# A change to a kernel

A Trainium2 kernel in raw Bass. Each change is traced through the code before it is run; then its result is given, and at the end why.

## The inputs

From the reference program:

~~~python
D_MODEL = 1024
BATCH = 1
SEQ = 256
DEPTH = 2
N_HEADS = 16
HEAD_DIM = D_MODEL // N_HEADS
N_MIXERS = 2
GRID_W = 64
NA_ROWS = 8
NA_COLS = 16
DIL_GROUPS = ((128, 1), (512, 4), (2048, 16))
N_GROUPS = len(DIL_GROUPS)
BAND_BLOCK = 128
D_FF = -(-8 * D_MODEL // (3 * 256)) * 256
RMS_EPS = 1e-6
NEG_INF = -1e30
N_A_LAYERS = (DEPTH + 1) // 2
N_B_LAYERS = DEPTH // 2
MEM_LEN = 256
EPS = 1e-6
N_NORMS = 8
D_FF_2 = 2816
RW_HEADS = 8
RW_HEAD_DIM = 64
RW_WIDTH = RW_HEADS * RW_HEAD_DIM
RW_DECAY_RANK = 64
RW_AAA_RANK = 64
RW_GATE_RANK = 128
RW_LN_EPS = 64e-5
RW_SIZES = (RW_WIDTH, RW_WIDTH, RW_WIDTH, RW_DECAY_RANK, RW_AAA_RANK, RW_GATE_RANK)
RW_IN = 3 * RW_WIDTH + RW_DECAY_RANK + RW_AAA_RANK + RW_GATE_RANK
RT_HEADS = 4
RT_KEY_DIM = 128
RT_VAL_DIM = 128
RT_WIDTH = RT_HEADS * RT_VAL_DIM
RT_CHUNK = 128
RT_ROPE_BASE = 10000.0
RT_SIZES = (RT_HEADS * RT_KEY_DIM, RT_HEADS * RT_KEY_DIM, RT_WIDTH, RT_WIDTH)
RT_IN = 2 * RT_HEADS * RT_KEY_DIM + 2 * RT_WIDTH
def setup_inputs(seed=0):
    out = dict(first_inputs(seed))
    for name, value in second_inputs(seed + 1).items():
        if name != "x":
            out[name + "_2"] = value
    return out
def setup_inputs(seed=0):
    import zlib
    import numpy as np
    out = dict(_drawn_inputs(seed))
    spreads = {}
    factors = {'mem_norm_g_2': 3.376,
     'rw_w2_2': 3.726,
     'rw_a0_2': 3.626,
     'rw_k_k_2': 2.827,
     'rw_ln_g_2': 6.831,
     'rw_ln_b_2': 6.542,
     'rt_gn_g_2': 6.495,
     'rt_gn_b_2': 6.355,
     'dsa_q_norm_g_2': 6.546,
     'dsa_kv_norm_g_2': 8.0,
     'sc_conv_b_2': 55.553}
    for name, (base, spread) in spreads.items():
        noise = np.random.default_rng([zlib.crc32(name.encode()), seed]).standard_normal(out[name].shape)
        drawn = base * np.exp(spread * noise) if base else spread * noise
        out[name] = __import__('jax').numpy.asarray(drawn.astype(out[name].dtype))
    for name, factor in factors.items():
        out[name] = (out[name] * factor).astype(out[name].dtype)
    return out
~~~

## The kernel

This version passes the check below. Parts that the changes do not touch are left out, as marked.

~~~python
from contextlib import ExitStack
import numpy as np
import concourse.bass as bass
from concourse import mybir
P = 128
D = 1024
T = 256
KT = D // P
FF = 2816
FT = FF // P
CHUNK = 2048
HEADS, HD = 16, 64
# ... lines 13 to 19 left out
STAGES = (
    ("na", 0), ("ffn", 0), ("dil", 0), ("ffn", 1),
# ... lines 22 to 24 left out
VECS = [(f"{s}{i}_pre", KT) for s, i in STAGES] + [
# ... lines 26 to 54 left out
def proj_chunks(kind):
    return {"na": 12, "ffn": FT, "dil": 36, "rwrt": 15, "xa": 6, "dsa": 9}[kind]
def out_tiles(kind):
    return {"na": 8, "ffn": FT, "dil": 8, "rwrt": 8, "xa": 4, "dsa": 8}[kind]
def n_chunks(stages):
    return sum(proj_chunks(k) + out_tiles(k) // 2 for k, _ in stages)
def build_program(nc, stages, wstream, xin, xtok, memin, memtok, vecs_d, gains_d, consts_d, rpb, small, out):
    NCH = n_chunks(stages)
    with ExitStack() as ctx:
        def sb(name, shape, dt=F32):
            return ctx.enter_context(nc.sbuf_tensor(name, shape, dt))
# ... lines 66 to 70 left out
        NORM = {"sq": 2, "hi": KT, "lo": KT, "mv": 1, "rs": 1, "bc": 1, "rb": 1}
        attn = lambda units, groups, H=1: {**{n: units for n in ("s", "sm", "pn", "pt", "pts", "pv")}, "p": H * units,
                                           "od": groups}
        ADDS = {"ffn": {n: FT for n in ("th", "a", "m", "hi2", "lo2")}, "na": {**attn(16, 8, 2), "oh": 8},
                "dil": {**attn(32, 8), "oh": 8}, "xa": {**attn(4, 4, 2), "oh": 4}, "dsa": attn(8, 8, 2), "rwrt": {}}
        base, count = {}, {}
        def shares(tag, group, adds):
            for n, by in adds.items():
                base[tag, n] = (f"{group}_{n}", count.get((group, n), 0))
                count[group, n] = base[tag, n][1] + by
        for s_, (kind_, _) in enumerate(stages):
            shares(f"s{s_}pre", "pre", {**NORM, "x": 4 if s_ else 0, "tr": KT if s_ else 0})
            shares(f"s{s_}", "ffn" if kind_ == "ffn" else "attn", ADDS[kind_])
            if kind_ == "xa":
                shares(f"s{s_}m", "mem", {"ld": 32, "sq": 2, "mv": 1, "rs": 1, "bc": 1, "rb": 1, "hi": KT, "lo": KT})
            shares(f"s{s_}post", "post", {"g": 16, "ob": 3, "sq": 4, "mv": 2, "rs": 2})
        shares("end", "pre", {"x": 4})
        def sg(tag, n):
            return sem(base[tag, n][0] if (tag, n) in base else f"{tag}_{n}")
# ... lines 90 to 92 left out
        xh = sb("xh", [P, KT, T], F32R)
        xl = sb("xl", [P, KT, T], F32R)
        raw = sb("raw", [P, 3, CHUNK])
        whi = sb("whi", [P, 3, CHUNK], F32R)
        wlo = sb("wlo", [P, 3, CHUNK], F32R)
# ... lines 98 to 118 left out
        pj = [ctx.enter_context(nc.psum_tensor(f"pj{i}", [P, 512], F32)) for i in range(3)]
# ... lines 120 to 142 left out
        w_lo = sem("w_lo")
        w_used = sem("w_used")
        pj_free = sem("pj_free")
# ... lines 146 to 170 left out
        def mm3(o, slot, b, k_hi, k_lo, first, last, inc=None):
            wh = whi[:, slot, b * P:(b + 1) * P]
            wl = wlo[:, slot, b * P:(b + 1) * P]
            nc.tensor.matmul(o, wh, k_hi, start=first, stop=False, skip_group_check=True)
            nc.tensor.matmul(o, wh, k_lo, start=False, stop=False, skip_group_check=True)
            return nc.tensor.matmul(o, wl, k_hi, start=False, stop=last, skip_group_check=True)
        def mm3t(o, wh, wl, k_hi, k_lo, first, last):
            nc.tensor.matmul(o, k_hi, wh, start=first, stop=False, skip_group_check=True)
            nc.tensor.matmul(o, k_lo, wh, start=False, stop=False, skip_group_check=True)
            return nc.tensor.matmul(o, k_hi, wl, start=False, stop=last, skip_group_check=True)
# ... lines 181 to 183 left out
        def tile_fm(bank, half, slot, hs=xh, ls=xl, off=0, lofs=0):
            first_of = split_tag.pop() if split_tag else None
            for k in range(KT):
                if first_of:
                    nc.tensor.wait_ge(*at(first_of, "lo", k + 1))
                last = mm3(bank[:, half * T:(half + 1) * T], slot, half * KT + k, hs[:, off + k, :], ls[:, lofs + k, :],
                           k == 0, k == KT - 1)
                if mid_tile and half == 1 and k == KT // 2:
                    mid_tile.pop()()
            return last
        def pair_tm(bank, slot, hs=xh, ls=xl, off=0, lofs=0):
            for t in range(2):
                tt = slice(t * P, (t + 1) * P)
                for k in range(KT):
                    wk = slice(k * T, (k + 1) * T)
                    last = mm3t(bank[:, t * T:(t + 1) * T], whi[:, slot, wk], wlo[:, slot, wk],
                                hs[:, off + k, tt], ls[:, lofs + k, tt], k == 0, k == KT - 1)
                    if mid_tile and t == 1 and k == KT // 2:
                        mid_tile.pop()()
            return last
        def few_tm(bank, half, slot, n):
            for t in range(2):
                tt = slice(t * P, (t + 1) * P)
                for k in range(KT):
                    wk = slice((half * KT + k) * P, (half * KT + k) * P + n)
                    last = mm3t(bank[:, half * T + t * P:half * T + t * P + n], whi[:, slot, wk], wlo[:, slot, wk],
                                xh[:, k, tt], xl[:, k, tt], k == 0, k == KT - 1)
# ... lines 211 to 216 left out
        def rsqrt(dve, y, x, n, tmp, tmi):
# ... lines 218 to 220 left out
            for _ in range(3):
# ... lines 222 to 224 left out
        def act_hi(act, g, gs, it, c):
            if isinstance(g, int) and g + 3 >= NCH:
                return
            act.wait_ge(w_used, g + 1)
            act.wait_ge(w_raw[gs], (it + 2) * 16)
            nc.scalar.activation(whi[:, gs, :], raw[:, gs, :], ACT.Copy).then_inc(w_hi, 1)
        def dve_lo(dve, g, gs):
# ... lines 232 to 234 left out
            nc.vector.tensor_tensor(wlo[:, gs, :], raw[:, gs, :], whi[:, gs, :].bitcast(F32),
                                    ALU.subtract).then_inc(w_lo, 1)
        def first_lo(dve, j):
            dve.wait_ge(w_hi, j + 1)
            nc.vector.tensor_tensor(wlo[:, j, :], raw[:, j, :], whi[:, j, :].bitcast(F32),
                                    ALU.subtract).then_inc(w_lo, 1)
# ... lines 241 to 247 left out
        END = FS - KT * T
        FX = F0[:, END - KT * T:END].rearrange("p (k t) -> p k t", t=T)
# ... lines 250 to 282 left out
        def pre_hi(act, tag, gain, perm, k):
# ... lines 284 to 286 left out
            nc.scalar.activation(xh[:, k, :] if not perm else perm_view(xh[:, k, :]),
# ... lines 288 to 295 left out
        def pre_act(act, tag, gain, perm):
# ... lines 297 to 299 left out
            for k in range(4, KT):
                pre_hi(act, tag, gain, perm, k)
        def pre_lo(dve, tag, gain, perm, k):
# ... lines 303 to 305 left out
            nc.vector.scalar_tensor_tensor(f(xl[:, k, :]), n(x_fm(tag, k)), v(gain, k), f(xh[:, k, :].bitcast(F32)),
# ... lines 307 to 311 left out
        def post_act(act, w, tag):
            for b in range(4):
                if b < 3:
                    act.wait_ge(*at(tag, "ob", b + 1))
                else:
                    act.wait_ge(w_used, w.g + 1)
# ... lines 318 to 320 left out
        def post_dve(dve, w, tag, half, nxt):
            tmp = [Sb[:, 0, :], Sb[:, 1, :], PTb[:, 0, :], PTb[:, 1, :]]
            def scaled(b):
                dve.wait_ge(*at(tag, "sq", b + 1))
                link(dve, nc.vector.scalar_tensor_tensor(tmp[b], acc[b][:, :], half * D ** 0.5,
# ... lines 326 to 352 left out
            if nxt[1]:
# ... lines 354 to 356 left out
                for k in range(6, KT):
                    pre_lo(dve, *nxt, k)
                bcast_dve(dve, nxt[0], rP[:, :], nxt[2])
        def out_pe(pe, w, nk, lo_at, tag, ready, nxt, beside=lambda pe, c: None, fill=lambda pe, n, g=0: None):
            post = tag + "post"
            def last_chunk(g):
                gs, k0 = g % 3, nk - 2
                pe.wait_ge(w_lo, g + 1)
                pe.wait_ge(*at(tag, ready, nk))
                for b in range(4):
                    t, h = divmod(b, 2)
                    for kk in range(2):
                        wk = slice(kk * D + h * 512, kk * D + (h + 1) * 512)
                        x = mm3t(acc[b][:, :], whi[:, gs, wk], wlo[:, gs, wk], AR[:, k0 + kk, t * P:(t + 1) * P],
                                 AR[:, lo_at + k0 + kk, t * P:(t + 1) * P], False, kk == 1)
                    if b == 3:
                        x.then_inc(w_used, 1)
# ... lines 374 to 377 left out
                fill(pe, 3, g + 1)
# ... lines 379 to 382 left out
                fill(pe, 4)
# ... lines 384 to 389 left out
                fill(pe, 4)
            def body(c, g, gs, it, p, ps):
# ... lines 392 to 394 left out
                pe.wait_ge(w_lo, g + 1)
                for kk in range(2):
                    pe.wait_ge(*at(tag, ready, c * 2 + kk + 1))
                    for b in range(4):
                        t, h = divmod(b, 2)
                        tt = slice(t * P, (t + 1) * P)
                        kt = 2 * c + kk
                        wk = slice(kk * D + h * 512, kk * D + (h + 1) * 512)
                        x = mm3t(acc[b][:, :], whi[:, gs, wk], wlo[:, gs, wk], AR[:, kt, tt],
                                 AR[:, lo_at + kt, tt], kt == 0, False)
                x.then_inc(w_used, 1)
# ... lines 406 to 413 left out
        def proj_pe(pe, w, n, tiles):
            def body(c, g, gs, it, p, ps):
                pe.wait_ge(w_lo, g + 1)
                pe.wait_ge(pj_free, p + 1)
                j = c % 3 if isinstance(c, int) else None
                tiles(c, (gs - w.g) % 3, pj[ps], gs).then_inc(w_used, 1)
                if after_chunk:
                    after_chunk.pop(0)()
            chunk_loop(pe, w, n, body, peel=min(n, len(after_chunk)), is_proj=True)
        def slices_pe(pe, w, n=2, fill=lambda pe, n: None):
            tag = split_tag.pop()
            for c in range(n):
                pe.wait_ge(w_lo, w.g + c + 1)
                pe.wait_ge(pj_free, w.p + c + 1)
            for k in range(KT):
                pe.wait_ge(*at(tag, "lo", k + 1))
                for c in range(n):
                    for half in range(2):
                        last = mm3(pj[(w.p + c) % 3][:, half * T:(half + 1) * T], (w.g + c) % 3, half * KT + k,
                                   xh[:, k, :], xl[:, k, :], k == 0 and half == 0, k == KT - 1)
                    if k == KT - 1:
                        last.then_inc(w_used, 1)
                if k < 4:
                    if k == 0:
                        pe.wait_ge(*at(tag, "x", 4))
                    turn_pe(pe, 0, k + 4)
                    turn_pe(pe, 1, k + 4).then_inc(sg(tag, "tr"), 1)
                if k == 3:
                    fill(pe, 5)
            w.g += n
            w.p += n
            bcast_pe(pe, tag, rsc[:, 2:4])
        def score_bank(u, U, i):
            if U["H"] == 1:
                return acc[u % 2]
# ... lines 449 to 455 stand in the diff
                    pe.wait_ge(*at(tag, "sm", u + 1 - back))
                if "ready" in U:
                    pe.wait_ge(pj_free, 3 + U["ready"])
                for i, (lhsT, rhs, c0, n) in enumerate(U["scores"]):
                    b = score_bank(u, U, i)
                    last = nc.tensor.matmul(b[:, c0:c0 + n], lhsT, rhs, start=True, stop=True)
                last.then_inc(sg(tag, "s"), 1)
            def transposes(u, U):
                pe.wait_ge(*at(tag, "pn", u + 1))
                if u >= 2:
                    pe.wait_ge(*at(tag, "pts", u - 1))
                for j in range(U["nk"] // P):
                    last = nc.tensor.transpose(acc[2 + u % 2][:, j * P:(j + 1) * P], Sb[:, u % 2, j * P:(j + 1) * P],
                                               ident)
                last.then_inc(sg(tag, "pt"), 1)
            def values(u, U):
                pe.wait_ge(*at(tag, "pts", u + 1))
                if U["grp"] >= deep:
                    pe.wait_ge(*at(tag, "od", U["per"] * (U["grp"] + 1 - deep)))
                for va, c0, o, first, fin in U["pv"]:
                    last = nc.tensor.matmul(o, va, PTb[:, u % 2, c0:c0 + P], start=first, stop=fin)
# ... lines 477 to 489 stand in the diff
                dve.wait_ge(*at(tag, "s", u + 1))
                if u >= 2:
                    dve.wait_ge(*at(tag, "pt", u - 1))
                H = U["H"]
                S = Sb[:, u % 2, 0:U["nk"]]
                n = U["nk"] // H
                for a in range(H):
                    x = U["soft"][a](S[:, a * n:(a + 1) * n], score_bank(u, U, a)[:, 0:n])
                link(dve, x)
                nc.vector.tensor_reduce(sm[:, H * (u % 2):H * (u % 2) + H], S.rearrange("p (a n) -> p a n", a=H), AXX,
                                        ALU.max, negate=True).then_inc(sg(tag, "sm"), 1)
            def softmax_b(u, U):
                H = U["H"]
                dve.wait_ge(*at(tag, "p", H * (u + 1)))
                n = U["nk"] // H
                r = sm[:, 8 + H * (u % 2):8 + H * (u % 2) + H]
                link(dve, nc.vector.reciprocal(r, sm[:, 4 + H * (u % 2):4 + H * (u % 2) + H]))
                for a in range(H):
                    S = Sb[:, u % 2, a * n:(a + 1) * n]
                    x = nc.vector.tensor_scalar(S, S, r[:, a:a + 1], None, ALU.mult)
                x.then_inc(sg(tag, "pn"), 1)
            softmax_a(u0, units[0])
            softmax_a(u0 + 1, units[1])
            for i, U in enumerate(units):
                if i - 1 not in busy:
                    softmax_b(u0 + i, U)
                if i + 2 < len(units):
                    softmax_a(u0 + i + 2, units[i + 2])
                if i and units[i - 1]["end"]:
                    finish(units[i - 1]["grp"])
                if i in busy and i + 1 < len(units):
                    softmax_b(u0 + i + 1, units[i + 1])
                after(i)
            finish(units[-1]["grp"])
        def attn_act(act, tag, units, u0, finish, after=lambda i: None):
# ... lines 525 to 543 left out
            exps(u0, units[0])
            exps(u0 + 1, units[1])
            for i, U in enumerate(units):
                copy_pt(u0 + i, U)
                if i and units[i - 1]["end"]:
                    fin(u0 + i - 1, units[i - 1])
                if i + 2 < len(units):
                    exps(u0 + i + 2, units[i + 2])
                after(i)
            fin(u0 + len(units) - 1, units[-1])
        def o_pair(grp):
            return (mb, pj[2])[grp % 2]
# ... lines 556 to 575 left out
        def ffn(tag, s, nxt):
            sh = FS - KT * T - 5 * T
# ... lines 578 to 581 left out
            def pe_f(pe, w):
                def tiles(c, j, bank, slot):
                    tile_fm(bank, 0, slot)
                    return tile_fm(bank, 1, slot)
# ... lines 586 to 589 left out
            def dve_f(dve, w):
                def body(c, g, gs, it, p, ps):
                    dve.wait_ge(w_used, g + 1)
                    nc.vector.tensor_tensor(GU.rearrange("p (a t) -> p a t", a=2),
                                            pj[ps][:, :].rearrange("p (a t) -> p a t", a=2),
                                            rP[:, None, :].to_broadcast([P, 2, T]), ALU.mult).then_inc(pj_free, 1)
# ... lines 596 to 609 left out
            def act_f(act, w):
                def body(c, g, gs, it, p, ps):
# ... lines 612 to 615 left out
                    act.wait_ge(pj_free, p + 4)
# ... lines 617 to 632 left out
        def first_keys(w, mt):
            at_ = [0, 0, 0]
            def fill(pe, n, g=0):
                if at_[0] == 0:
                    at_[1:] = g % 3, w.p % 3
                    pe.wait_ge(w_lo, g + 1)
                    pe.wait_ge(pj_free, w.p + 1)
                    pe.wait_ge(*at(mt, "lo", KT))
                for i in range(at_[0], at_[0] + n):
                    half, k = divmod(i, KT)
                    last = mm3(pj[at_[2]][:, half * T:(half + 1) * T], at_[1], i, mem_hi[:, k, :], mem_lo[:, k, :],
                               k == 0, k == KT - 1)
                at_[0] += n
                if at_[0] == 16:
                    last.then_inc(w_used, 1)
            early_keys[mt] = fill
            return fill
        def mem_act(act, mt, c):
# ... lines 651 to 655 left out
            if c == 1:
                for k in range(KT):
                    nc.scalar.activation(mem_hi[:, k, :], mem_raw[:, k, :], ACT.Copy, scale=v("mem_g", k))\
                        .then_inc(sg(mt, "hi"), 1)
        def mem_dve(dve, mt, c):
# ... lines 661 to 666 left out
            if c == 2:
                for k in range(KT):
                    dve.wait_ge(*at(mt, "hi", k + 1))
                    nc.vector.scalar_tensor_tensor(mem_lo[:, k, :], mem_raw[:, k, :], v("mem_g", k),
                                                   mem_hi[:, k, :].bitcast(F32), ALU.mult, ALU.subtract)\
                        .then_inc(sg(mt, "lo"), 1)
        def mem_load(act, mt):
            act.dma_start(mem_tok, memtok).then_inc(sg(mt, "ld"), 16)
            act.dma_start(mem_raw, memin).then_inc(sg(mt, "ld"), 16)
        def mem_pool(gp, mt):
            gp.wait_ge(*at(mt, "mv", 1))
            nc.gpsimd.tensor_tensor(mem_rs, mn[:, 4:6], power[:, 0:2], ALU.pow).then_inc(sg(mt, "rs"), 1)
        def mixer(tag, kind, s, nxt):
            take = arena()
            na = kind == "na"
            ntr = 2 if na else 6
            QBs, KBs, VBs = ([take(ntr, T) for _ in range(2)], [take(ntr, T) for _ in range(2)],
                             [take(ntr, 2, P) for _ in range(2)])
            if na:
                NB = take(4, 2 * 4 * T)
                MK = take(64)
            else:
                DM = take(2, 512)
            one_bank = lambda grp: mb[:, 0:T]
            Mx = lambda n: sem(f"{tag}_{n}")
            hi_f, lo_f = split_out(tag, not na, one_bank)
            NCP = 3 * ntr // 2
# ... lines 694 to 701 stand in the diff
                    us[UP * ps_]["ready"] = p0 + NCP * (ps_ + 1)
                return us
            def na_units(ps_):
                QB, KB, VB = QBs[ps_ % 2], KBs[ps_ % 2], VBs[ps_ % 2]
                heads = (slice(0, 64), slice(64, 128))
                out_ = []
                for hl, t in ((0, 0), (0, 1), (1, 0), (1, 1)):
                    grp, tt, h = 2 * ps_ + hl, slice(t * P, (t + 1) * P), 4 * ps_ + 2 * hl
                    sc = [(QB[rr, hl, tt], KB[rr, hl, :], 0, T) for rr in heads]
                    pv = [(VB[:, hl, j, rr], a * T + j * P, one_bank(grp)[rr, tt], j == 0, j == 1)
                          for j in range(2) for a, rr in enumerate(heads)]
                    soft = [lambda S, ps, b=NB[:, ps_, (4 * t + 2 * hl + a) * T:(4 * t + 2 * hl + a + 1) * T]: nc.vector.scalar_tensor_tensor(
                        S, ps, HD ** -0.5, b, ALU.mult, ALU.add) for a in range(2)]
                    out_.append(dict(scores=sc, pv=pv, nk=2 * T, H=2, soft=soft, grp=grp, per=1, end=t == 1))
                return out_
            def dil_units(ps_):
                QB, KB, VB = QBs[ps_ % 2], KBs[ps_ % 2], VBs[ps_ % 2]
                out_ = []
                for hl, hp_, t in ((a, b, c) for a in range(2) for b in range(2) for c in range(2)):
                    h, grp, b = 4 * ps_ + 2 * hl + hp_, 2 * ps_ + hl, 3 * hl
                    rows, tt = slice(64 * hp_, 64 * hp_ + 64), slice(t * P, (t + 1) * P)
                    sc = [(QB[rows, b, tt], KB[rows, b, :], 0, T),
                          (QB[rows, b + 1, tt], KB[rows, b + 1, tt], T, P),
                          (QB[rows, b + 2, tt], KB[rows, b + 2, tt], T + P, P)]
                    vs = [VB[:, b, 0, rows], VB[:, b, 1, rows], VB[:, b + 1, t, rows], VB[:, b + 2, t, rows]]
                    pv = [(va, j * P, one_bank(grp)[rows, tt], j == 0, j == 3) for j, va in enumerate(vs)]
                    soft = [lambda S, ps, t=t, h=h: nc.vector.scalar_tensor_tensor(
                        S, DM[:, t, :], slopes[:, h:h + 1], ps, ALU.mult, ALU.add)]
                    out_.append(dict(scores=sc, pv=pv, nk=512, H=1, soft=soft, grp=grp, per=1, end=hp_ == 1 and t == 1))
                return out_
            def pe_f(pe, w):
                def tiles(c, j, bank, slot):
                    if j == 2:
                        return pair_tm(bank, slot)
                    tile_fm(bank, 0, slot)
                    return tile_fm(bank, 1, slot)
                def proj(c, n):
                    proj_pe(pe, w, n, lambda c0, j, bank, slot: tiles(c0, (c + j) % 3, bank, slot))
                def columns():
                    pe.wait_ge(*at(tag + "pre", "rb", 1))
                    for t in range(2):
                        last = nc.tensor.matmul(mb[:, 508 + t:509 + t], rP[:, t * P:(t + 1) * P], ident[:, 0:1],
                                                start=True, stop=True)
                    last.then_inc(Mx("rp"), 1)
                units = all_units(w.p)
                if na:
                    proj(0, NCP)
                else:
                    slices_pe(pe, w)
# ... lines 751 to 757 stand in the diff
                dve.wait_ge(Mx("tm"), 16)
                dve.wait_ge(Mx(f"tl{ps_}"), 16)
                b = NB[:, ps_, :].rearrange("p (a c) -> p a c", c=64)
                link(dve, nc.vector.tensor_tensor(b, b, MK[:, None, :].to_broadcast([P, 2 * 4 * 4, 64]), ALU.add))
            def dve_f(dve, w):
                def evac(ps_, c):
                    dve.wait_ge(w_used, w.g + 1)
                    bank, (i, j) = pj[w.p % 3], divmod(c, 3)
                    QB, KB, VB = QBs[ps_ % 2], KBs[ps_ % 2], VBs[ps_ % 2]
                    qs = 1.0 if na else HD ** -0.5
                    def fm(half, d, scale):
                        return nc.vector.scalar_tensor_tensor(d, bank[:, half * T:(half + 1) * T], scale, rP[:, :],
                                                              ALU.mult, ALU.mult)
                    if j < 2:
                        fm(0, QB[:, 2 * i + j, :], qs)
                        x = fm(1, KB[:, 2 * i + j, :], 1.0)
                    else:
                        for t in range(2):
                            x = nc.vector.tensor_scalar(VB[:, 2 * i:2 * i + 2, t, :],
                                                        bank[:, t * T:(t + 1) * T].rearrange("p (b n) -> p b n", b=2),
                                                        rsc[:, 2 + t:3 + t], None, ALU.mult)
                    x.then_inc(pj_free, 1)
                    dve_lo(dve, w.g, w.g % 3)
                    w.g += 1
                    w.p += 1
                for c in range(NCP):
                    if c == 2 and not na:
                        dve.wait_ge(Mx("rp"), 1)
                        link(dve, nc.vector.tensor_copy(rsc[:, 2:4], mb[:, 508:510]))
                    evac(0, c)
                if na:
                    bias_pass(dve, 0)
                else:
                    dve.wait_ge(Mx("tl"), 16)
                    dve.wait_ge(sem("in_slopes"), 16)
                def behind(u):
                    ps_ = u // UP
                    for c in chunks_behind(u):
# ... lines 796 to 803 stand in the diff
            def act_f(act, w):
                act_phase(act, w, NCP, is_proj=True)
                attn_act(act, tag, all_units(0), 0, hi_f,
                         after=lambda u: [act_phase(act, w, 1, is_proj=True) for _ in chunks_behind(u)])
                out_act(act, w, s, 8)
            def load(sp):
                if na:
                    sp.dma_start(MK, c_dram("na_mask")).then_inc(Mx("tm"), 16)
                    for ps_ in range(4):
                        sp.dma_start(NB[:, ps_, :], rpb[ps_, :, :]).then_inc(Mx(f"tl{ps_}"), 16)
                else:
                    sp.dma_start(DM.rearrange("p a n -> p (a n)"), c_dram("dist")).then_inc(Mx("tl"), 16)
            return pe_f, dve_f, act_f, load
        def xattn(tag, kind, s, nxt):
            XH = 4
            take = arena()
            take(16, T)
            take(16, T)
            Q = take(XH, T)
            Kb = take(XH, T)
            V = take(2, XH * P)
            mt = tag + "m"
            units = [two_heads(lambda h, t: Q[:, h, t * P:(t + 1) * P], lambda h: Kb[:, h, :],
                               lambda h, j: V[:, j, h * P:(h + 1) * P],
                               lambda t: lambda S, ps: nc.vector.tensor_scalar(S, ps, P ** -0.5, None, ALU.mult), t, g)
                     for g in range(2) for t in range(2)]
            def pair_of(a, grp):
                return a[:, 2 * grp:2 * grp + 2, :].rearrange("p a t -> p (a t)")
# ... lines 832 to 839 left out
            def pe_f(pe, w):
                def q_tiles(c, j, bank, slot):
                    tile_fm(bank, 0, slot)
                    return tile_fm(bank, 1, slot)
                def k_tiles(c, j, bank, slot):
                    tile_fm(bank, 0, slot, AR, AR, 16, 24)
                    return tile_fm(bank, 1, slot, AR, AR, 16, 24)
                def v_tiles(c, j, bank, slot):
                    return pair_tm(bank, slot, AR, AR, off=16, lofs=24)
# ... lines 849 to 854 left out
                pe.wait_ge(pj_free, 3 + w.p)
                attn_pe(pe, tag, units, 0)
                out_pe(pe, w, 4, 8, tag, "od", nxt)
            def dve_f(dve, w):
                for dst, r in ((Kb[:, 0:2, :], rM), (Q[:, 0:2, :], rP), (Q[:, 2:4, :], rP), (Kb[:, 2:4, :], rM)):
                    dve.wait_ge(w_used, w.g + 1)
                    src = pj[w.p % 3][:, :].rearrange("p (a t) -> p a t", a=2)
                    nc.vector.tensor_tensor(dst, src, r[:, None, :].to_broadcast([P, 2, T]), ALU.mult)\
                        .then_inc(pj_free, 1)
# ... lines 864 to 866 left out
                def vbody(c, g, gs, it, p, ps):
                    dve.wait_ge(w_used, g + 1)
                    for t in range(2):
                        x = nc.vector.tensor_scalar(V[:, t, 2 * c * P:(2 * c + 2) * P], pj[ps][:, t * T:(t + 1) * T],
                                                    mem_rs[:, t:t + 1], None, ALU.mult)
                    x.then_inc(pj_free, 1)
                    dve_lo(dve, g, gs)
                chunk_loop(dve, w, 2, vbody, is_proj=True)
                attn_dve(dve, tag, units, 0, lo_f(dve))
                out_dve(dve, w, 4)
            def act_f(act, w):
                act_phase(act, w, 6, is_proj=True)
                attn_act(act, tag, units, 0, hi_f)
                out_act(act, w, s, 4)
            return pe_f, dve_f, act_f
        def dsa(tag, kind, s, nxt):
            DH, TOPK = 8, 64
            take = arena()
            CQ = take(3, T)
# ... lines 886 to 895 left out
            QL = take(8, T)
# ... lines 897 to 904 left out
            S = lambda n: sem(f"{tag}_{n}")
# ... lines 906 to 908 left out
            units = [two_heads(lambda h, t: QL[:, ql(h), t * P:(t + 1) * P], lambda h: CQ[:, 2, :],
# ... lines 910 to 913 left out
            def lbank(v_, odd):
                return ([pj[2], mb] if odd else [pj[0], pj[1]])[v_ % 2][:, 0:T]
            def pe_f(pe, w):
                def tiles(c, j, bank, slot):
                    for half in range(2):
                        i = 2 * c + half
                        if i == 4:
                            last = few_tm(bank, half, slot, 8)
                        elif i < 17:
                            last = tile_fm(bank, half, slot)
                    return last
                slices_pe(pe, w)
                for c in range(2, 9):
                    proj_pe(pe, w, 1, lambda c0, j, bank, slot, c=c: tiles(c, j, bank, slot))
# ... lines 928 to 943 left out
                for W, banks in ((UQ, (acc[1], acc[2])), (QIw, (acc[3], pj[0]))):
# ... lines 945 to 954 left out
                for h in (0, 2, 4, 6, 1, 3, 5, 7):
                    rows = slice(64 * (h % 2), 64 * (h % 2) + 64)
# ... lines 957 to 961 left out
                for v_ in range(8):
                    t, a = divmod(v_, 4)
                    if v_ >= 2:
                        pe.wait_ge(S("relu"), v_ - 1)
                    for odd in range(2):
                        rows = slice(64 * odd, 64 * odd + 64)
# ... lines 968 to 972 left out
                attn_pe(pe, tag, units, 0)
                pe.wait_ge(*at(tag, "od", DH))
                for h in range(DH):
                    rows = slice(64 * (h % 2), 64 * (h % 2) + 64)
# ... lines 977 to 982 left out
            def dve_f(dve, w):
                for c in range(9):
                    dve.wait_ge(w_used, w.g + 1)
                    bank = pj[w.p % 3]
                    for half in range(2):
                        i = 2 * c + half
                        src = bank[:, half * T:(half + 1) * T]
# ... lines 990 to 995 left out
                    x.then_inc(pj_free, 1)
# ... lines 997 to 1017 left out
                for v_ in range(8):
                    t, a = divmod(v_, 4)
# ... lines 1020 to 1034 left out
                for _ in range(TOPK // 8):
# ... lines 1036 to 1042 left out
                attn_dve(dve, tag, units, 0, lambda grp: None)
# ... lines 1044 to 1050 left out
            def act_f(act, w):
                for c in range(9):
                    act_phase(act, w, 1, is_proj=True)
                    if c == 1:
                        act.wait_ge(pj_free, 3 + w.p)
# ... lines 1056 to 1058 left out
                for d, bank in ((QT[:, 0:2], acc[1]), (QT[:, 2:4], acc[2]), (QI[:, 0:2], acc[3]), (QI[:, 2:4], pj[0])):
# ... lines 1060 to 1075 left out
                attn_act(act, tag, units, 0, fin)
# ... lines 1077 to 1101 left out
        def rwrt(tag, kind, s, nxt):
# ... lines 1103 to 1157 left out
            Sx = lambda n: sem(f"{tag}_{n}")
# ... lines 1159 to 1161 left out
            def hrows(h):
                return slice(64 * (h % 2), 64 * (h % 2) + 64)
            def u4(bank):
                return bank[:, :].rearrange("p (a n) -> p a n", n=P)
            def pe_f(pe, w):
                tt = lambda t: slice(t * P, (t + 1) * P)
                slices_pe(pe, w)
                for c in range(2, 15):
                    def tiles(c0, j, bank, slot, c=c):
                        if c in (4, 5):
                            return pair_tm(bank, slot)
                        tile_fm(bank, 0, slot)
                        return tile_fm(bank, 1, slot)
                    proj_pe(pe, w, 1, tiles)
                pe.wait_ge(pj_free, 3 + w.p)
# ... lines 1177 to 1181 left out
                rb = [pj[0], pj[1], pj[2], mb]
                for h in range(4):
                    pe.wait_ge(Sx("rot"), 5 + h)
                    for st in range(2):
                        last = nc.tensor.matmul(rb[h][:, st * T:(st + 1) * T], RK[:, h, tt(st)], RQ[:, h, :],
                                                start=True, stop=True)
                    last.then_inc(Sx("rs"), 1)
                for h in range(4):
                    pe.wait_ge(Sx("rd"), h + 1)
                    for t in range(2):
                        for st in range(t + 1):
                            last = nc.tensor.matmul(acc[t][:, h * P:(h + 1) * P], STt[:, h, st, tt(t)],
# ... lines 1194 to 1203 left out
                for i in range(4):
                    nc.tensor.matmul(pj[i // 2][:, (i % 2) * T:(i % 2 + 1) * T], WA2[0:64, i * P:(i + 1) * P],
# ... lines 1206 to 1214 left out
                for i in range(4):
                    last = nc.tensor.matmul((pj[2], mb)[i // 2][:, (i % 2) * T:(i % 2 + 1) * T], blk, KS[:, i, :],
                                            start=True, stop=True)
                last.then_inc(Sx("ss"), 1)
                for t in range(2):
                    if t == 0:
                        pe.wait_ge(Sx("lrd"), 6)
                    for i in range(4):
                        last = nc.tensor.transpose(acc[t][:, i * P:(i + 1) * P], V[:, i, tt(t)], ident)
# ... lines 1224 to 1231 left out
                for x, src in enumerate((BT, KTt)):
                    for t in range(2):
                        bank = (acc[0], acc[1], pj[0], pj[1])[2 * x + t]
                        for i in range(4):
                            last = nc.tensor.transpose(bank[:, i * P:(i + 1) * P], src[:, i, tt(t)], ident)
                        last.then_inc(Sx("tt"), 1)
                pe.wait_ge(Sx("bvd"), 1)
                ub = [acc[2], acc[3], pj[2], mb]
                for u in range(16):
                    t, h = divmod(u, 8)
# ... lines 1242 to 1245 left out
                    nc.tensor.matmul(ub[u % 4][:, 0:T], BT[rr, h // 2, tt(t)], ar, start=True, stop=True)
                    last = nc.tensor.matmul(ub[u % 4][:, T:2 * T], KTt[rr, h // 2, tt(t)], ar, start=True, stop=True)
# ... lines 1248 to 1250 left out
                for kind_, banks in ((2, (acc[0], acc[1])), (3, (pj[0], pj[1]))):
                    for u in range(16):
                        t, h = divmod(u, 8)
# ... lines 1254 to 1256 left out
                zb = [acc[2], acc[3], pj[2], mb]
                for lv in range(6):
# ... lines 1259 to 1268 left out
                    for g in range(4):
# ... lines 1270 to 1272 left out
                        za = (acc[0], acc[1], pj[0], pj[1])[g]
# ... lines 1274 to 1285 left out
                yb = [pj[0], pj[1], pj[2], mb]
                for c in range(4):
                    t, half = divmod(c, 2)
                    cr = slice(64 * half, 64 * half + 64)
# ... lines 1290 to 1331 left out
            def dve_f(dve, w):
# ... lines 1333 to 1337 left out
                for c in range(15):
                    dve.wait_ge(w_used, w.g + 1)
                    bank = pj[w.p % 3]
                    for half in range(2):
                        src = bank[:, half * T:(half + 1) * T]
                        i = 2 * c + half
# ... lines 1344 to 1347 left out
                        elif i < 12:
                            x = nc.vector.tensor_scalar(RV[:, half, (c - 4) * T:(c - 3) * T], src,
                                                        rsc[:, 2 + half:3 + half], None, ALU.mult)
# ... lines 1351 to 1359 left out
                    x.then_inc(pj_free, 1)
# ... lines 1361 to 1363 left out
                dve.wait_ge(pj_free, 3 + w.p)
                dve.wait_ge(Sx("ld"), 16 * 7)
                dve.wait_ge(Sx("sw"), 1)
                for n, i in enumerate((4, 5, 6, 7, 0, 1, 2, 3)):
# ... lines 1368 to 1373 left out
                rb = [pj[0], pj[1], pj[2], mb]
# ... lines 1375 to 1409 left out
                for b in range(2):
                    link(dve, nc.vector.tensor_scalar(SS[:, b * 512:(b + 1) * 512], (pj[2], mb)[b][:, :], 1e-24, None,
# ... lines 1412 to 1432 left out
                for t in range(2):
                    ts_ = slice(t * P, (t + 1) * P)
# ... lines 1435 to 1439 left out
                for t in range(2):
                    ts_ = slice(t * P, (t + 1) * P)
# ... lines 1442 to 1449 left out
                ub = [acc[2], acc[3], pj[2], mb]
# ... lines 1451 to 1457 left out
                for x_, banks in ((W1, (acc[0], acc[1])), (YP, (pj[0], pj[1]))):
# ... lines 1459 to 1465 left out
                zb = [acc[2], acc[3], pj[2], mb]
                dve.wait_ge(Sx("zi"), 4)
                for lv in range(6):
                    for g in range(4):
                        us = slice(4 * g, 4 * g + 4)
# ... lines 1471 to 1474 left out
                    for g in range(4):
                        us = slice(4 * g, 4 * g + 4)
# ... lines 1477 to 1479 left out
                        nc.vector.tensor_tensor(Z[:, us, :], Z[:, us, :],
                                                u4((acc[0], acc[1], pj[0], pj[1])[g]), ALU.add).then_inc(Sx("zn"), 1)
# ... lines 1482 to 1491 left out
                for c in range(4):
                    t, half = divmod(c, 2)
                    cr = slice(64 * half, 64 * half + 64)
# ... lines 1495 to 1514 left out
                yb = [pj[0], pj[1], pj[2], mb]
                for t in range(2):
                    link(dve, nc.vector.tensor_tensor(YP[:, t, :], YP[:, t, :], acc[t][:, :], ALU.add))
                for t in range(2):
                    rr = slice(64, 128) if t == 0 else slice(0, 128)
# ... lines 1520 to 1538 left out
            def act_f(act, w):
                for c in range(15):
                    act_phase(act, w, 1, is_proj=True)
                act.wait_ge(pj_free, 3 + w.p)
# ... lines 1543 to 1556 left out
                for dst, banks, off in ((LD, (pj[0], pj[1]), HW0), (A, (acc[0], acc[1]), HA0)):
# ... lines 1558 to 1571 left out
                for n in range(4):
                    x, t = divmod(n, 2)
                    act.wait_ge(Sx("tt"), n + 1)
                    nc.scalar.activation(TM[:, x, t, :], (acc[0], acc[1], pj[0], pj[1])[n][:, :], ACT.Copy)\
                        .then_inc(Sx("ttc"), 1)
                zb = [acc[2], acc[3], pj[2], mb]
# ... lines 1578 to 1594 left out
        from_stage = {"ffn": lambda tag, k, s, nxt: ffn(tag, s, nxt), "na": mixer, "dil": mixer, "xa": xattn, "dsa": dsa, "rwrt": rwrt}
        plan = []
        for s, (kind, idx) in enumerate(stages):
# ... lines 1598 to 1603 left out
        def _(sp):
# ... lines 1605 to 1614 left out
            with sp.Fori(1, NCH // 3) as i:
                for j in range(3):
                    sp.wait_ge(w_lo, i * 3 + (j - 2))
                    sp.dma_start(raw[:, j:j + 1, :], wstream[bass.ds(i * 3 + j, 1), :, :].rearrange("a p n -> p a n"))\
                        .then_inc(w_raw[j], 16)
            for g in range(NCH // 3 * 3, NCH):
                sp.wait_ge(w_lo, g - 2)
                sp.dma_start(raw[:, g % 3, :], wstream[g, :, :]).then_inc(w_raw[g % 3], 16)
            for i, (h, t) in enumerate(((0, 0), (0, 1), (1, 0), (1, 1))):
                sp.wait_ge(*at("end", "x", i + 1))
                hh = slice(h * 512, (h + 1) * 512)
# ... lines 1626 to 1628 left out
        def _(act):
# ... lines 1630 to 1633 left out
            for i in range(2):
# ... lines 1635 to 1638 left out
                nc.scalar.activation(whi[:, i, :], raw[:, i, :], ACT.Copy).then_inc(w_hi, 1)
# ... lines 1640 to 1642 left out
            nc.scalar.activation(whi[:, 2, :], raw[:, 2, :], ACT.Copy).then_inc(w_hi, 1)
# ... lines 1644 to 1652 left out
        def _(dve):
            w = Walk()
            nc.vector.memset(nt[:, :], 0.0).then_inc(pj_free, 3)
            dve.wait_ge(pj_free, 3)
# ... lines 1657 to 1674 left out
        def _(gp):
# ... lines 1676 to 1689 left out
        def _(pe):
# ... lines 1691 to 1714 left out
def fm_tile(W, c):
    return W[:, c:c + P].reshape(KT, P, P).transpose(1, 0, 2).reshape(P, KT * P)
def tm_tiles(W, c0, c1):
    a = np.concatenate([W[:, c0:c0 + P], W[:, c1:c1 + P]], axis=1)
    a = a.reshape(KT, P, 2 * P).transpose(1, 0, 2).reshape(P, KT * 2 * P)
    return [a[:, :KT * P], a[:, KT * P:]]
# ... lines 1721 to 1725 left out
def stage_tiles(kind, idx, w):
    if kind == "ffn":
        wg, wu, _ = ffn_weights(idx, w)
        return [x for j in range(FT) for x in (fm_tile(wg, j * P), fm_tile(wu, j * P))]
    if kind == "na":
# ... lines 1731 to 1736 left out
def ffn_weights(idx, w):
    if idx < 2:
        return w["ffn_w_gate"][idx], w["ffn_w_up"][idx], w["ffn_w_down"][idx]
    l, j = divmod(idx - 2, 2)
    return w["ffn_w_gate_2"][l, j], w["ffn_w_up_2"][l, j], w["ffn_w_down_2"][l, j]
def out_weight(kind, idx, w):
    if kind == "ffn":
        return ffn_weights(idx, w)[2]
    return {"na": w["na_w_o"][0], "dil": w["dil_w_o"][0], "rwrt": w["ev_w_out_2"][0], "dsa": w["od_w_out_2"][0],
            "xa": w["xa_wo_2"][idx if kind == "xa" else 0]}[kind]
def host_arrays(stages, w):
# ... lines 1748 to 1757 left out
    for kind, idx in STAGES:
        if kind == "ffn" and idx < 2:
            a = (w["norm_ffn_pre"][idx], w["norm_ffn_post"][idx])
        elif kind in ("na", "dil"):
            i = 0 if kind == "na" else 1
# ... lines 1763 to 1773 left out
    vec = np.concatenate([cols(gains[n]) for n, _ in VECS], axis=1)
    fm = lambda a: np.ascontiguousarray(a.T.reshape(KT, P, T).transpose(1, 0, 2))
# ... lines 1776 to 1781 left out
def bias_tables(a):
    padded = np.concatenate([np.zeros(63, np.float32), a, np.zeros(63, np.float32)])
    p, t, h = np.arange(P), np.arange(2), np.arange(4)
    r, c, ps_ = np.arange(4), np.arange(64), np.arange(4)
    row = 2 * t[None, :] + p[:, None] // 64
    at = 63 - (p % 64)[:, None, None, None, None] + (4 * ps_[:, None, None, None, None, None] + h[:, None, None]) * 465 \
        + ((7 - row)[:, :, None, None, None] + r[:, None]) * 31 + 15 + c
    return padded[at].reshape(4, P, 2 * 4 * T)
def const_tables():
# ... lines 1791 to 1827 left out
    return np.concatenate([np.asarray(c[n], f) for n, _ in CONSTS], axis=1)
# ... lines 1829 to 1849 left out
~~~

## The check

Each version is built for the chip and then run in the instruction-level simulator with its race detector on. The run must end, and the outputs must be finite and agree with the reference within bounds. A version can fail by a data race, a semaphore race, a deadlock, NaN or inf, wrong values, a read of memory that it has not written, or a refusal by the build. The simulator fills memory that was never written with NaN and refuses most reads of bytes that still belong to an earlier tile.

## Change 1, to the kernel above

~~~diff
--- before.py
+++ after.py
@@ -449,7 +449,7 @@
             if U["per"] == 2:
                 return ((acc[0], acc[1]), (pj[0], pj[1]))[u % 2][i]
             return acc[i]
-        def attn_pe(pe, tag, units, u0, deep=2, after=lambda i: None):
+        def attn_pe(pe, tag, units, u0, deep=2, fill=lambda i, j: None):
             def scores(u, U):
                 back = 2 if U["H"] == 1 or U["per"] == 2 else 1
                 if u >= back:
@@ -477,13 +477,16 @@
                 last.then_inc(sg(tag, "pv"), 1)
             scores(u0, units[0])
             scores(u0 + 1, units[1])
+            fill(-1, 2)
             for i, U in enumerate(units):
                 if i + 2 < len(units):
                     scores(u0 + i + 2, units[i + 2])
+                fill(i, 0)
                 transposes(u0 + i, U)
+                fill(i, 1)
                 if i:
                     values(u0 + i - 1, units[i - 1])
-                after(i)
+                fill(i, 2)
             values(u0 + len(units) - 1, units[-1])
         def attn_dve(dve, tag, units, u0, finish, after=lambda i: None, busy=()):
             def softmax_a(u, U):
@@ -694,8 +697,24 @@
             UP = 4 if na else 8
             def chunks_behind(u):
                 ps_, i = divmod(u, UP)
-                n = 2 if na else 6
-                return range(NCP * i // n, NCP * (i + 1) // n) if ps_ < 3 and i < n else range(0)
+                if ps_ == 3:
+                    return ()
+                if na:
+                    return (((0,), (1, 2)) if ps_ == 0 else ((0, 1), (2,)))[i] if i < 2 else ()
+                if i > 5:
+                    return ()
+                return (((0,), (1, 2), (3,), (4, 5), (6,), (7, 8)) if ps_ == 0
+                        else ((0, 1), (2,), (3,), (4, 5), (6,), (7, 8)))[i]
+            def step_table():
+                steps = {}
+                for ps_ in range(3):
+                    first = UP * ps_ - 2 if ps_ else 0
+                    points = [(i, j) for i in range(first, UP * ps_ + UP - 2) for j in range(3)][:-1]
+                    if ps_ == 0:
+                        points = [(-1, 2)] + points
+                    for m, point in enumerate(points):
+                        steps[point] = 16 * NCP * (m + 1) // len(points) - 16 * NCP * m // len(points)
+                return steps
             def all_units(p0):
                 us = [U for ps_ in range(4) for U in (na_units if na else dil_units)(ps_)]
                 for ps_ in range(4):
@@ -751,7 +770,27 @@
                     mid_tile.append(columns)
                     proj(2, 1)
                     proj(3, NCP - 3)
-                attn_pe(pe, tag, units, 0, deep=1, after=lambda u: [proj(c, 1) for c in chunks_behind(u)])
+                steps, done = step_table(), [0]
+                def fill(i, j):
+                    for _ in range(steps.get((i, j), 0)):
+                        c, n = divmod(done[0], 16)
+                        if n == 0:
+                            pe.wait_ge(w_lo, w.g + 1)
+                            pe.wait_ge(pj_free, w.p + 1)
+                        half, k = divmod(n, KT)
+                        o, slot = pj[w.p % 3][:, half * T:(half + 1) * T], w.g % 3
+                        if c % 3 == 2:
+                            wk, tt = slice(k * T, (k + 1) * T), slice(half * P, (half + 1) * P)
+                            last = mm3t(o, whi[:, slot, wk], wlo[:, slot, wk], xh[:, k, tt], xl[:, k, tt],
+                                        k == 0, k == KT - 1)
+                        else:
+                            last = mm3(o, slot, n, xh[:, k, :], xl[:, k, :], k == 0, k == KT - 1)
+                        if n == 15:
+                            last.then_inc(w_used, 1)
+                            w.g += 1
+                            w.p += 1
+                        done[0] += 1
+                attn_pe(pe, tag, units, 0, deep=1, fill=fill)
                 pe.wait_ge(*at(tag, "od", 8))
                 out_pe(pe, w, 8, 8, tag, "od", nxt)
             def bias_pass(dve, ps_):
@@ -796,8 +835,8 @@
                         if ps_ and c == 0:
                             dve.wait_ge(*at(tag, "pv", UP * ps_))
                         evac(ps_ + 1, c)
-                    if na and ps_ < 3 and u % UP == 1:
-                        bias_pass(dve, ps_ + 1)
+                    if na and u in (0, 3, 7):
+                        bias_pass(dve, 1 + (u + 1) // 4)
                 attn_dve(dve, tag, all_units(0), 0, lo_f(dve), after=behind,
                          busy=[u for u in range(4 * UP) if len(chunks_behind(u))])
                 out_dve(dve, w, 8)
~~~

### Trace

**Step 1. The diff in order.**
- `attn_pe`: the hook `after(i)` becomes `fill(i, j)`. It is called at (-1,2), after `scores` (i,0), after `transposes` (i,1) and after `values(i-1)` (i,2). It touches PE order only.
- `chunks_behind`: a new split of chunks over units, used by DVE and ACT.
- `step_table`: spreads 16*NCP matmul triples per pass over points (i,j).
- `pe_f`: the new `fill` writes `pj[w.p % 3]`, reads `whi`/`wlo` slot `w.g % 3` and `xh`/`xl`, waits on `w_lo` and `pj_free`, and increments `w_used`.
- `behind`: `bias_pass` moves to u = 0, 3, 7 and writes `NB[:, 1..3]`.

**Step 2. Operands of the new `fill`.** With `half, k = divmod(n, KT)`, the branch `mm3(o, slot, n, ...)` takes weight block n = half*8+k, which equals `half * KT + k` in `tile_fm`. The branch `c % 3 == 2` takes `wk = k*T..` and `tt = half*P..`, the operands of `pair_tm` with t = half. NCP is 3 or 9, both multiples of 3, so the running c keeps the same kind as the pass-local c. Each half starts with k == 0. The start in half 1 clears bits only after half 0 is complete, because n runs 0..15. Closed.

**Step 3. Do interleaved attention matmuls meet an open `pj` group?** For na and dil `per` is 1, so `score_bank` gives `acc[0]`/`acc[1]`. Transposes go to `acc[2 + u % 2]` and values to `one_bank` = `mb[:, 0:T]`. None is a `pj` bank, and the Trainium skill's PSUM page makes the clearing of bits local to a bank and quadrant. Closed.

**Step 4. What a chunk start requires.** `nc.vector.memset(nt[:, :], 0.0).then_inc(pj_free, 3)` starts the count at 3 and each `evac` adds 1. `pe.wait_ge(pj_free, w.p + 1)` at chunk p therefore needs chunk p-3 evacuated. Within a pass, chunk c needs chunk c-3 evacuated by DVE.

**Step 5. na, pass 0 (UP 4, NCP 3).** The points are (-1,2), (0,0), (0,1), (0,2), (1,0), (1,1), 8 steps each. Chunks end at (0,0), (0,2), (1,1). The banks were freed by the three chunks before attention. DVE takes c0 after u=0 and c1, c2 after u=1. Before `behind(1)` it needs `softmax_a(3)` (pt 2, from `transposes(1)`) and `softmax_b(2)` (from `exps(2)`). Both come without `values` or `scores(4)`. `scores(4)` at i=2 then finds `ready` satisfied. Closed.

**Step 6. na, pass 1.** The points are i = 2..5, 11 in all. The sums are 4, 8, 13, 17, 21, 26, 30, 34, 39, 43, 48. Chunks start at (2,0), (3,0), (4,1) and need the pass 0 evacuations, done by u=1. DVE at u=4 wants `pv` 4, from `values(3)` at i=4. The start at (4,1) ahead of it needs only pass 0's c2. Pass 2 has the same shape four units later. Closed.

**Step 7. `bias_pass`.** It runs for ps 1, 2, 3 after u = 0, 3, 7, while the first softmax of those passes is issued at i = 2, 6, 10. `1 + (u + 1) // 4` gives 1, 2, 3. It waits for `tm` and `tl{ps_}`, and each pass has its own slice of NB. Closed.

**Step 8. dil, pass 0 (UP 8, NCP 9).** There are 18 points, 8 steps each. The starts are c3 (1,2), c4 (2,1), c5 (3,0), c6 (3,2), c7 (4,1), c8 (5,0). The evacuations are c0 after u=0; c1, c2 after 1; c3 after 2; c4, c5 after 3; c6 after 4; c7, c8 after 5. For c7 at (4,1), c4 was evacuated after u=3. DVE reached that with `transposes(3)` and c5, which ends at (3,1). There is no `pv` condition, since `if ps_ and c == 0` is false in this pass. `finish(0)` at DVE i=4 wants `values(3)`, behind (4,1), whose c4 is already freed. Closed.

**Step 9. dil, pass 1.** `first = 8*1 - 2 = 6`, and i runs 6..13: 24 points less the last, so 23. The running sums 144(m+1)//23 are 6, 12, 18, 25, 31, 37, 43, 50, 56, ... Point m = 7 is (8,1): 144*7//23 = 43 and 144*8//23 = 50, so steps 43 to 49 are issued there. Step 48 is `divmod(48, 16)` = chunk 3, n = 0. Chunks 0 and 1 end at (6,2) and (7,2); chunk 2 ends inside this same call.

Does that start get its bank? Chunk 3 waits `pj_free` for the evacuation of this pass's chunk 0. `chunks_behind(8)` has ps_ = 1, i = 0 and gives `(0, 1)`, so DVE evacuates chunk 0 in `behind(8)`. First comes `if ps_ and c == 0: dve.wait_ge(*at(tag, "pv", UP * ps_))`, that is `pv` 8. One unit gives one `pv`, so the eighth comes from `values(7)`.

PE order at i = 8 is `scores(10)`, `fill(8, 0)`, `transposes(8)`, `fill(8, 1)`, and only then `values(units[7])`. The matmuls of `values(7)` stand behind the wait inside `fill(8, 1)`.

**Step 10. Can any other increment open the cycle?** `pv` is incremented only in `values`, and `values(6)` at i=7 leaves it at 7 for the stage. All seven increments come from units 0..6. `pj_free` grows by DVE evacuation only. Before DVE reaches chunk 0 of pass 1, exactly nine pass 0 evacuations are done, which serve chunks 0, 1 and 2 of pass 1 and no fourth. The weight side agrees: `w_lo` for chunk 3 is produced by `dve_lo` in the same `evac`. PE waits for DVE's evacuation, and DVE waits for PE's later matmul. The cycle holds on every schedule.

The previous code issued its projections in `after(i)`, behind `values(i-1)`, so `pv` 8 was already queued.

**Step 11. Anything met earlier?** In dil, `transposes(8)` wants pn 9. `softmax_b(8)` is at the head of DVE i = 8, since 7 is not in `busy`, so PE does reach (8,1). Whether `after_chunk` still holds an entry at attention time is in left-out lines; nothing printed shows one.

**Step 12. Weighing.** The na stage and dil pass 0 trace cleanly, as do the operands and banks. Dil pass 1 stops at point (8,1) with a closed circle between `pj_free` and `pv`, fixed by program order. The forecast is a deadlock, with no earlier data fault seen.

Verdict before the run: it deadlocks (chance of passing: 3 in 100).

### Result

The version deadlocked.

~~~text
DeadlockException: Deadlock detected!
simulate(): machine quiescent with 23 timeline(s) still parked — deadlock:
  core 0 I-16618: parked on SemWait { wait: SyncWait { sync_type: semaphore, id: 104, ant_name: Some("w_lo"), wait_mode: sem_ge_reg, wait_value: None, wait_reg: Some("SP_tmp_83") }, receive_overhead_ns: 0 }
  core 0 I-3041: parked on SemWait { wait: SyncWait { sync_type: semaphore, id: 129, ant_name: Some("attn_oh"), wait_mode: sem_ge_imm, wait_value: Some(10), wait_reg: None }, receive_overhead_ns: 7 }
  core 0 I-5815: parked on SemWait { wait: SyncWait { sync_type: semaphore, id: 183, ant_name: Some("post_mv"), wait_mode: sem_ge_imm, wait_value: Some(5), wait_reg: None }, receive_overhead_ns: 35 }
[cut]
~~~

## Trying a fix

Step 9 found it. In the message, which is cut, `attn_oh` at 10 is `na`'s 8 plus `dil`'s second group, ending with unit 7; `post_mv` at 5 is `dil`'s after four. `step_table` must keep step 48 behind `values(7)`; point (8,2) does.

~~~diff
--- before.py
+++ after.py
@@ -715,4 +715,7 @@
                     for m, point in enumerate(points):
                         steps[point] = 16 * NCP * (m + 1) // len(points) - 16 * NCP * m // len(points)
+                    if ps_ and not na:
+                        steps[UP * ps_, 1] -= 2
+                        steps[UP * ps_, 2] += 2
                 return steps
             def all_units(p0):
~~~

Points (8,1) and (16,1) now issue 5 steps and end at 48, so chunk 2 completes there and chunk 3 starts at (8,2) or (16,2), behind the needed `values`. The total stays 144. Later starts, at (1,1), (2,0), (3,0), (4,0) and (4,2) relative to the pass, find their banks evacuated. The left-out ACT weight path could still hide a wait or race, but the printed order gives none. Chance of passing: 90 in 100.

The patched version passed the check.

The run confirms that with step 48 at (8,2), and its counterpart at (16,2), `dil` ends within bounds; a chip run was not made. The patch cures the fault. It gives up two steps ahead of `values` in each of the two later `dil` passes, now issued behind it; the rest of the change stands. The 2 is fitted to 23 points and NCP 9, so another split needs a recount.

## Why change 1 failed

The rule is in the code: each engine's queue is in order, and a semaphore wait holds all that stands behind it. A wait in `fill` must therefore never need, directly or through another engine, PE work that stands behind it. Before the change the projections ran in `after(i)`, behind `values(i-1)`, so the same `pv` wait was already fed. A chip would hang too; no chip run was made.

The trace in hindsight. The forecast was right, by the real cause. Steps 9 and 10 decided it, and their counts hold; the patched version passes with only the split at two points changed.

Step 9 leaves one wait out. Its "First comes `if ps_ and c == 0`" is true inside `behind(8)`, but in the loop for i = 8, `finish(units[i - 1]["grp"])` precedes `after(i)`, and unit 7 ends group 1, so DVE meets `finish` of group 1 earlier. The cycle is unchanged, since that too needs `values(7)`.

The counts of steps 5, 6 and 8 recount correctly, and the passing run bears them out. Step 11 rested partly on left-out lines about `after_chunk`.

To carry over. When projection work is moved ahead of `values` in an in-order queue, find the point where each chunk starts, and with three banks look at the evacuation of the chunk three before it. Check that no wait on the way to that evacuation, including those in `finish`, needs work that stands behind the start in the same queue. Here the fourth chunk of a later `dil` pass is the one that fails.
